# A change to a kernel

A Trainium2 kernel in raw Bass. Each change is traced through the code before it is run; then its result is given, and at the end why.

## The inputs

From the reference program:

~~~python
D_MODEL = 1024
BATCH = 1
SEQ = 256
DEPTH = 2
DEC_BATCH = 8
DEC_SEQ = 1
PAST_LEN = 2048
PAGE_SIZE = 128
N_HEADS = 4
HEAD_DIM = 64
GROUP_W = N_HEADS * HEAD_DIM
A_Q_LORA = 256
A_KV_LORA = 128
A_NOPE = 64
A_ROPE = 32
A_V = HEAD_DIM
ROPE_THETA = 10000.0
B_PATTERNS = ((128, 1), (512, 4), (2048, 16))
B_WIN_MAX = 2048
C_DK = HEAD_DIM
C_DV = HEAD_DIM
D_DK = 128
D_DV = HEAD_DIM
CHUNK = 64
Q_BLOCK = 128
D_FF = 2816
EPS = 1e-6
NEG_BIG = -1e30
MLA_SCALE = 1.0 / math.sqrt(A_NOPE + A_ROPE)
B_SCALE = 1.0 / math.sqrt(HEAD_DIM)
IN_WIDTHS = (A_Q_LORA, A_KV_LORA, A_ROPE,
             GROUP_W, GROUP_W, GROUP_W,
             N_HEADS * C_DK, N_HEADS * C_DK, N_HEADS * C_DV, N_HEADS, N_HEADS, N_HEADS * C_DV,
             N_HEADS * D_DK, N_HEADS * D_DK, N_HEADS * D_DV, N_HEADS * D_DV)
N_IN = sum(IN_WIDTHS)
kernel_name = 'hybrid_mla_dilated_mlstm_hgrn2_step'
~~~

The reference program's inputs, by name, type and shape:

~~~text
x_prompt: float32 [1, 256, 1024]
x_sample: float32 [8, 1, 1024]
cache_mla_latent: float32 [2, 160, 128, 128]
cache_mla_krope: float32 [2, 160, 128, 32]
cache_swa_k: float32 [2, 8, 2048, 4, 64]
cache_swa_v: float32 [2, 8, 2048, 4, 64]
state_mlstm_C: float32 [2, 8, 4, 64, 64]
state_mlstm_n: float32 [2, 8, 4, 64]
state_mlstm_m: float32 [2, 8, 4]
state_hgrn_S: float32 [2, 8, 4, 128, 64]
page_table: int32 [8, 16]
g_ffn1: float32 [2, 1024]
w1_gate: float32 [2, 1024, 2816]
w1_up: float32 [2, 1024, 2816]
w1_down: float32 [2, 2816, 1024]
g_mix: float32 [2, 1024]
w_in: float32 [2, 1024, 3752]
a_gq: float32 [2, 256]
a_wuq: float32 [2, 256, 384]
a_gqn: float32 [2, 64]
a_gqr: float32 [2, 32]
a_gkv: float32 [2, 128]
a_gkr: float32 [2, 32]
a_wukv: float32 [2, 128, 512]
a_gkn: float32 [2, 64]
b_gq: float32 [2, 64]
b_gk: float32 [2, 64]
c_bi: float32 [2, 4]
c_bf: float32 [2, 4]
c_gout: float32 [2, 256]
d_lb_logits: float32 [2, 512]
d_gout: float32 [2, 256]
w_out: float32 [2, 1024, 1024]
g_ffn2: float32 [2, 1024]
w2_gate: float32 [2, 1024, 2816]
w2_up: float32 [2, 1024, 2816]
w2_down: float32 [2, 2816, 1024]
~~~

## The kernel

This version passes the check below. Parts that the changes do not touch are left out, as marked.

~~~python
import concourse.bass as bass
from concourse import mybir
from contextlib import ExitStack
D_MODEL, SEQ, DEPTH, DEC, PAST, PAGE = 1024, 256, 2, 8, 2048, 128
H, HD, GW = 4, 64, 256
QL, KVL, NOPE, ROPE, DK = 256, 128, 64, 32, 128
D_FF, EPS = 2816, 1e-6
PATTERNS = ((128, 1), (512, 4), (2048, 16))
P = 128
NT = SEQ + DEC
KC = D_MODEL // P
FT = D_FF // P
BLK = 3
ROWS = (P, P, DEC)
QKW = NOPE + ROPE
PAGES = PAST // PAGE
NPAT = len(PATTERNS)
W_B, W_C, W_I, W_O = QL + KVL + ROPE, QL + KVL + ROPE + 3 * GW, QL + KVL + ROPE + 6 * GW, QL + KVL + ROPE + 6 * GW + 2 * H
W_DQ = W_O + GW
W_DF, W_DI, W_DG = W_DQ + H * DK, W_DQ + 2 * H * DK, W_DQ + 2 * H * DK + GW
N_IN = W_DG + GW
CQ, CKV, CKR, BQ, BK, BV = 0, QL, QL + KVL, W_B, W_B + GW, W_B + 2 * GW
MQ, MK, MV = W_C, W_C + GW, W_C + 2 * GW
DI, GATE = MV + GW, MV + 2 * GW
TMW = GATE + 2 * GW
SLABS = [(0, W_B, CQ), (BQ, 2 * GW, BQ), (BV, GW, BV), (MQ, 2 * GW, MQ), (MV, GW + 2 * H, MV),
         (W_O, GW, GATE), (W_DQ, H * DK, None), (W_DF, H * DK, None), (W_DI, GW, DI), (W_DG, GW, GATE + GW)]
OUT_SLABS = [(0, 3), (3, 3), (6, 2)]
NG = FT // 2
ND = KC
FFN_SLABS = NG + ND
MIX_SLABS = len(SLABS) + len(OUT_SLABS)
RING = 3
LAYER_SLABS = 2 * FFN_SLABS + MIX_SLABS
assert LAYER_SLABS % RING == 0
SLOT = 2 * KC * 2 * P
G_Q, G_KV, G_KR, G_BQ, G_BK = 0, QL, QL + KVL, QL + KVL + ROPE, QL + KVL + ROPE + HD
G_QN = G_BK + HD
G_QR, G_KN = G_QN + NOPE, G_QN + NOPE + ROPE
G_OUT = G_KN + NOPE
G_N = G_OUT + 2 * GW
LEVELS = [128, 64, 32, 16, 8, 4, 2, 1]
K_ID = 0
K_AADD = P
K_BADD = K_AADD + 3 * P
K_BMUL = K_BADD + 3 * P
K_WM = K_BMUL + 3 * P
K_LV = K_WM + 3 * P
K_SELH = K_LV + (len(LEVELS) - 1) * P
K_SELJ = K_SELH + H * P
K_COS = K_SELJ + 32
K_SIN = K_COS + BLK * ROPE // 2
K_N = K_SIN + BLK * ROPE // 2
X_MQ, X_MK, X_MV, X_DI, X_CO, X_DG, X_QD, X_F, X_K, X_I, X_LF = 0, 64, 128, 192, 256, 320, 384, 512, 640, 768, 769
X_N = 770
A_SCALE, B_SCALE, M_SCALE, D_SCALE = (NOPE + ROPE) ** -0.5, HD ** -0.5, HD ** -0.5, DK ** -0.5
X_MIN = -43.0
RING_LAT = 2 * RING - 1
K_SLOTS = 2
KR_RING = range(3, 7)
RUNS = 8
N_STORE = 8
N_PSTATE = 4
N_SSTATE = 3 * 4 + 1
N_SCRATCH = 11
QUADS = 4
CREDIT = 2
OUT_CREDIT = 3
RMAX = bass.bass_isa.ReduceOp.max
def tickets():
    out = []
    for n, (_, _, col) in enumerate(SLABS):
        if col is None:
            out += [(n, "head", h) for h in range(H)]
        else:
            out += [(n, "rows", b) for b in range(BLK)]
        if n == 4:
            out += [(n, "gate", 0), (n, "gate", 1)]
    return out
TICKETS = tickets()
NTK = len(TICKETS)
def build(nc, t):
    f32 = mybir.dt.float32
    ACT, ALU, AX = mybir.ActivationFunctionType, mybir.AluOpType, mybir.AxisListType
    MUL, ADD, SUB, MAX, MIN = ALU.mult, ALU.add, ALU.subtract, ALU.max, ALU.min
    ctx = ExitStack()
    with ctx:
        def sb(name, shape, dt=f32):
            return ctx.enter_context(nc.sbuf_tensor(name, shape, dt))
        made = {}
        def sem(name):
            if name not in made:
                made[name] = ctx.enter_context(nc.semaphore(name))
            return made[name]
# ... lines 95 to 98 left out
        TM = sb("TM", [P, BLK, TMW])
# ... lines 100 to 138 left out
        sst = sb("sst", [P, 10])
        decs = sb("decs", [P, 9, (PAGES + 1) * H])
        SB = sb("SB", [P, DEC, NPAT, H])
        jq = sb("jq", [P, 2 * 16 + 3 * 32])
        nst = sb("nst", [P, 16])
        red = sb("red", [P, 2 * HD + 1])
        HS = sb("HS", [32, 2, HD])
        vT = sb("vT", [P, 2, DEC])
        bsum = sb("bsum", [P, DEC, 2, H])
        U = sb("U", [P, 8968])
        def cut(buf, at, *shape):
            n = 1
            for d in shape:
                n *= d
            v = buf[:, at:at + n]
            if len(shape) == 1:
                return v
            names = "abcd"[:len(shape)]
            return v.rearrange("p (" + " ".join(names) + ") -> p " + " ".join(names), **dict(zip(names[1:], shape[1:])))
# ... lines 158 to 160 left out
        QT = cut(U, 0, H, SEQ)
        KT = cut(U, 1024, H, SEQ)
        pairT = cut(U, 2048, 4, 2, SEQ)
        S = cut(U, 4096, H, 3 * P)
        PT = cut(U, 5632, H, 3 * P)
        WT = cut(U, 7168, H, 3 * P)
        CGS = cut(U, 8704, H, HD + 1)
# ... lines 168 to 180 left out
        ATD = cut(U, 0, H, 3, P)
        HCD = cut(U, 2048, 2, 2 * H, HD)
        QP = [cut(U, 3072, H, SEQ), cut(hf, 0, H, SEQ)]
        KP = [cut(U, 4096, H, SEQ), cut(U, 5120, H, SEQ)]
        KE = cut(U, 5120, 2, H, DK)
        TMPD = cut(U, 6144, H, 2, P)
        DGS = cut(U, 6144, H, HD)
        E2 = cut(U, 7168, H, SEQ)
        SM = cut(U, 7168, 3, H, DK)
        sqo = cut(U, 3072, 2, 2 * H, HD)
        QD = cut(actf, 0, H, NT)
        FD = cut(actf, H * NT, H, NT)
        KD = cut(actf, 2 * H * NT, H, NT)
# ... lines 194 to 198 left out
        CG = cut(hf, 0, KC, NT)
        latU = cut(U, 0, DEC - RING_LAT, PAGES, KVL)
        def lat(b):
            if b >= RING_LAT:
                return latU[:, b - RING_LAT]
            return cut(ring[:, (FFN_SLABS + len(SLABS) + b // 2) % RING, :], (b % 2) * PAGES * KVL, PAGES, KVL)
        latT = cut(TM[:, 0, :], 0, PAGES, P)
        SQ = cut(TM[:, 1, :], 0, 4, GW)
        krT = cut(TM[:, 1, :], 4 * GW, 4 * P)
        part = cut(TM[:, 1, :], 4 * GW + 4 * P, KVL)
        rsk = decs[:, 0, :]
        num, ssq, SA, PA = (decs[:, 1 + 2 * i:3 + 2 * i, :] for i in range(4))
        VB = cut(U, 0, DEC, NPAT, GW)
        Qbc = cut(U, 6144, DEC, GW)
        SI = cut(U, 8192, X_N)
        KB = cut(hf, 0, K_SLOTS, NPAT, GW)
# ... lines 215 to 219 left out
        STC = cut(actf, 0, 16, HD)
        STD = cut(actf, 1024, 32, HD)
        OUTER = cut(actf, 3072, 32, HD)
        banks = ctx.enter_context(nc.psum_tensor("bank", [P, 8 * 512], f32))
        ps = [banks[:, 512 * i:512 * (i + 1)] for i in range(8)]
        page_pairs = [banks[:, 512 * i:512 * (i + 2)].rearrange("p (k n) -> p k n", k=2) for i in (4, 6)]
        def bank(i, rows, *shape):
            return cut(ps[i], 0, *shape)[0:rows]
# ... lines 228 to 232 left out
        def kr(b):
            w = PAGES * ROPE
            if b in KR_RING:
                return cut(ring[:, (FFN_SLABS + len(SLABS) + RING - 1) % RING, :], PAGES * KVL + (b - KR_RING[0]) * w, w)
            return {0: cut(actf, FT * NT - w, w), 1: rp[:, :, :].rearrange("p a n -> p (a n)")[:, 0:w],
                    2: sg[:, :, :].rearrange("p a n -> p (a n)")[:, 0:w], DEC - 1: cut(U, 6144, w)}[b]
        def rep(ap, at, n):
            shape = list(ap.shape)
            return ap.unsqueeze(at).broadcast_to(shape[:at] + [n] + shape[at:])
# ... lines 242 to 245 left out
        def slab_arrived(eng, l, n, more=0):
            eng.wait_ge(loaded[n % RING], (l * (LAYER_SLABS // RING) + more + (n // RING + 1)) * 32)
        def settled(eng):
            eng.sem_inc(sem("settled"), 1)
        block = ctx.enter_context(nc.Block())
        @block.sync
        def _(sp):
# ... lines 253 to 255 left out
            for j in range(RUNS):
                sp.dma_start(pidx[j * PAGES:(j + 1) * PAGES, DEPTH, :], t["page_table"].rearrange("o (b g) -> g (o b)", b=DEC),
                             allow_slow_non_contiguous=True).then_inc(sem("constants_loaded"), 16)
            for dst, name in ((cst, "constants"), (gcols, "g_col"), (lbx, "lb_col"), (cbias, "c_bias")):
# ... lines 260 to 263 left out
                def gate_up(j, n):
                    dst = ring[:, n % RING, :].rearrange("p (g c n) -> p g c n", g=2, c=KC)
                    sp.dma_start(dst[:, 0], gate[:, :, bass.ds(j * (2 * P), 2 * P)]).then_inc(loaded[n % RING], 16)
                    sp.dma_start(dst[:, 1], up[:, :, bass.ds(j * (2 * P), 2 * P)]).then_inc(loaded[n % RING], 16)
                def down_tile(m, n):
                    dst = ring[:, n % RING, 0:FT * P].rearrange("p (c n) -> p c n", c=FT)
                    for k in range(0, FT, FT // 2):
                        sp.dma_start(dst[:, k:k + FT // 2], down[:, k:k + FT // 2, bass.ds(m * P, P)])\
                            .then_inc(loaded[n % RING], 16)
# ... lines 273 to 296 left out
                def halves(src, c, w, n):
                    dst = ring[:, n % RING, 0:KC * w].rearrange("p (c n) -> p c n", c=KC)
                    for k in range(0, KC, KC // 2):
                        sp.dma_start(dst[:, k:k + KC // 2], src[:, k:k + KC // 2, c:c + w]).then_inc(loaded[n % RING], 16)
# ... lines 301 to 336 left out
            def gather_latents(b):
                pool.indirect_dma_start(lat(b).rearrange("p g c -> p (g c)"), None, lat_runs,
                                        bass.IndirectOffsetOnAxis(ap=pidx[:, DEPTH, b:b + 1], axis=0)).then_inc(pages_loaded[b], 16)
            def gather_rotary(b):
                pool.indirect_dma_start(kr(b), None, kr_runs,
                                        bass.IndirectOffsetOnAxis(ap=pidx[:, DEPTH, b:b + 1], axis=0)).then_inc(pages_loaded[b], 16)
            def shift(l, f):
                n = (PAST - 1) * GW
                for b in range(DEC // 2):
                    pool.wait_ge(sem("ffn_tiles"), l * (2 * FT) + (f * FT + 5 * b + 1 + CREDIT))
                    for x in ("k", "v"):
                        src = t[f"cache_swa_{x}"][bass.ds(l, 1)].rearrange("a b t w -> (a b) (t w)")
                        dst = t[f"s_swa_{x}"][bass.ds(l, 1)].rearrange("a b t w -> (a b) (t w)")
                        i = f * (DEC // 2) + b
                        pool.dma_start(dst[i:i + 1, 0:n].rearrange("a (q n) -> (a q) n", q=64),
                                       src[i:i + 1, GW:GW + n].rearrange("a (q n) -> (a q) n", q=64))\
                            .then_inc(sem("window_shifted"), 16)
            qd, fd, kd = (jq[:, 32 + 32 * g:64 + 32 * g] for g in range(3))
            q, k = jq[:, 0:16], jq[:, 16:32]
            def state_d_decay(l):
                pool.drain()
                pool.wait_ge(sem("state_m"), l + 1)
                pool.tensor_tensor(OUTER, rep(kd, 2, HD), rep(SI[:, X_DI:X_DI + HD], 1, 32), MUL)
                pool.tensor_tensor(STD, STD, rep(fd, 2, HD), MUL)
            def state_d_products(l):
                pool.drain()
                pool.tensor_tensor(STD, STD, OUTER, ADD)
                pool.drain()
                pool.tensor_tensor(OUTER, STD, rep(qd, 2, HD), MUL).then_inc(sem("state_d_products"), 1)
            def state_c_decay(l):
                pool.drain()
                pool.wait_ge(sem("state_exp"), l + 1)
                settled(pool)
                pool.tensor_scalar(k, k, sst[:, 8:9], M_SCALE, MUL, MUL)
                pool.tensor_scalar(cut(actf, 0, 1024), cut(actf, 0, 1024), sst[:, 7:8], None, MUL)
                pool.tensor_scalar(nst[:, :], nst[:, :], sst[:, 7:8], None, MUL)
            def state_c_products(l):
                pool.drain()
                pool.wait_ge(sem("state_d_summed"), l + 1)
                settled(pool)
                O16 = OUTER[:, 0:16, :]
                pool.tensor_tensor(O16, rep(k, 2, HD), rep(SI[:, X_MV:X_MV + HD], 1, 16), MUL)
                pool.tensor_tensor(nst[:, :], nst[:, :], k, ADD)
                pool.drain()
                pool.tensor_tensor(STC, STC, O16, ADD)
                pool.tensor_tensor(k, nst[:, :], q, MUL)
                pool.drain()
                pool.tensor_tensor(O16, STC, rep(q, 2, HD), MUL).then_inc(sem("states_updated"), 1)
# ... lines 385 to 416 left out
                def level_decays(i):
                    half = LEVELS[i]
                    n = SEQ // (2 * half)
                    mid = max(half - 1, 0)
                    for h in range(H):
                        fv, dv = (v.rearrange("p (n s) -> p n s", n=n) for v in (FD[:, h, 0:SEQ], D1v[:, h, :]))
                        last = pool.tensor_tensor(dv, fv, rep(fv[:, :, mid], 2, 2 * half), SUB)
                    last.then_inc(sem("level_diff"), 1)
# ... lines 425 to 517 left out
        def _(act):
# ... lines 519 to 525 left out
            def inverse_roots(dst, src, widths):
                for a, b, w in widths:
                    act.activation(dst[:, a:b], src[:, a:b], ACT.Ln, bias=eps[0:dst.shape[0], :], scale=1.0 / w)
                act.drain()
                lo, hi = widths[0][0], widths[-1][1]
                return act.activation(dst[:, lo:hi], dst[:, lo:hi], ACT.Exp, scale=-0.5)
            def norm(l, k):
                act.wait_ge(sem("mean_square"), l * 3 + (k + 1))
                inverse_roots(rstd, bank(6, P, NT), [(0, NT, D_MODEL)]).then_inc(sem("rstd_ready"), 1)
            def sigmoid(dst, src):
                act.activation(dst, src, ACT.Exp, scale=-1.0)
                act.drain()
                act.activation(dst, dst, ACT.Ln, bias=1.0)
                act.drain()
                return act.activation(dst, dst, ACT.Exp, scale=-1.0)
            def ffn(l, f):
                with act.Fori(0, FT // 2) as j:
                    for q in range(2):
                        act.wait_ge(sem("gate_up_out"), l * (2 * FT) + j * 2 + (f * FT + q + 1))
                        act.activation(sg[:, q, :], bank(2 * q, P, NT), ACT.Exp, scale=-1.0).then_inc(sem("gate_exp"), 1)
# ... lines 546 to 564 left out
            def softmax_exp(l, a):
                act.wait_ge(sem("scores_shifted"), l * 2 + (a + 1))
                act.activation(S[:, :, :], S[:, :, :], ACT.Exp).then_inc(sem("scores_exp"), 1)
                for h in range(H):
                    act.wait_ge(sem("probs_turned"), (l * 2 + a) * H + (h + 1))
                    act.copy(PT[:, h, :], bank(4 + h, P, 3 * P)).then_inc(sem("probs_copied"), 1)
            with act.Fori(0, DEPTH) as l:
# ... lines 572 to 650 left out
                act.activation(CG[0:H, 2, :], CG[0:H, 2, :], ACT.Ln, bias=1.0).then_inc(sem("mgate_log"), 1)
                act.wait_ge(sem("mweights"), l + 1)
                act.activation(WT[:, :, :], WT[:, :, :], ACT.Exp, scale=-1.0)
                act.activation(wd[:, :, :], wd[:, :, :], ACT.Exp, scale=-1.0)
                act.activation(emt[:, :, :], gT[:, 2:4, :], ACT.Exp, scale=-1.0).then_inc(sem("mweights_exp"), 1)
                for i, half in enumerate(LEVELS):
                    if i:
                        act.wait_ge(sem("level_ready"), l * len(LEVELS) + i)
                    act.wait_ge(sem("level_diff"), l * len(LEVELS) + (i + 1))
                    if half > 1:
                        dv, ev = (v.rearrange("p h (n r s) -> p (h n) r s", r=2, s=half) for v in (D1v, E1v))
                        act.activation(ev[:, :, 0, :], dv[:, :, 0, :], ACT.Exp, scale=-1.0)
                        act.activation(ev[:, :, 1, :], dv[:, :, 1, :], ACT.Exp).then_inc(sem("level_exp"), 1)
                    else:
                        act.activation(E1v, D1v, ACT.Exp)
                        act.activation(E2[:, :, :], D1v, ACT.Exp, scale=-1.0).then_inc(sem("level_exp"), 1)
                act.wait_ge(sem("levels_done"), l + 1)
                for h in range(H):
                    last = act.activation(E1v[:, h, :], FD[:, h, 0:SEQ], ACT.Exp, scale=-1.0, bias=FD[:, h, SEQ - 1:SEQ])
                last.then_inc(sem("end_exp"), 1)
                act.wait_ge(sem("end_turned"), l + 1)
                for i in range(2):
                    act.copy(KE[:, i], bank(6 + i, P, H, DK))
                for i in range(3):
                    last = act.copy(SM[0:DEC, i], bank(i, DEC, H, DK))
                last.then_inc(sem("end_copied"), 1)
                act.wait_ge(sem("row_squares"), l * 4 + 3)
                inverse_roots(rs, st, [(0, 16, HD)]).then_inc(sem("row_roots"), 1)
                for i in range(4):
                    act.wait_ge(sem("mixed_out"), l * 4 + (i + 1))
                    act.copy(o_T[:, 4 + i, 0:SEQ], bank(4 + i, P, SEQ)).then_inc(sem("mixed_turned"), 1)
                act.wait_ge(sem("rows_stored"), (l + 1) * 16 * N_STORE)
                def copy_pages(b, c):
                    act.wait_ge(sem("lat_turned"), (l * DEC + b) * 4 + (c + 1))
                    act.copy(latT[:, 4 * c:4 * c + 4, :], bank(c % 2, P, 4, P)).then_inc(sem("lat_copied"), 1)
                def roots(b):
                    act.wait_ge(sem("page_taken"), (l * DEC + b + 1) * PAGES)
                    inverse_roots(rsk, ssq[:, b % 2, :], [(0, PAGES * H, NOPE)]).then_inc(sem("page_roots"), 1)
                def exps(b):
                    act.wait_ge(sem("latent_shifted"), l * DEC + (b + 1))
                    act.activation(PA[:, b % 2, :], SA[:, b % 2, :], ACT.Exp, scale=A_SCALE).then_inc(sem("latent_exp"), 1)
                    if b == 3:
                        act.wait_ge(sem("state_m"), l + 1)
                        act.activation(sst[:, 7:10], sst[:, 4:7], ACT.Exp).then_inc(sem("state_exp"), 1)
                copy_pages(0, 0)
                for b in range(DEC):
                    for c in range(4):
                        if c < 3:
                            copy_pages(b, c + 1)
                        elif b + 1 < DEC:
                            copy_pages(b + 1, 0)
                        if c == 2:
                            act.wait_ge(sem("kr_turned"), l * DEC + (b + 1))
                            act.copy(krT, bank(2, P, 4 * P)).then_inc(sem("kr_copied"), 1)
                        for g in range(4 * c, 4 * c + 4, 2):
                            n = (l * DEC + b) * PAGES + g
                            act.wait_ge(sem("page_out"), n + 2)
                            act.activation(SQ[:, g % 4:g % 4 + 2, :], page_pairs[g // 2 % 2][:, :, 0:GW], ACT.Square)\
                                .then_inc(sem("page_squared"), 2)
                        if b and c == 0:
                            roots(b - 1)
                        if b > 1 and c == 1:
                            exps(b - 2)
                roots(DEC - 1)
                exps(DEC - 2)
                exps(DEC - 1)
                act.wait_ge(sem("oA_out"), l + 1)
                for i in range(2):
                    last = act.copy(o_T[:, i, :], bank(4 + i, P, NT))
                last.then_inc(sem("oA_copied"), 1)
                for i in range(4):
                    act.wait_ge(sem("q_spread"), l * 4 + (i + 1))
                    last = act.copy(Qbc[:, 2 * i:2 * i + 2, :], bank(i, P, 2, GW))
                last.then_inc(sem("q_spread_copied"), 1)
                act.wait_ge(sem("vnew_turned"), l + 1)
                act.copy(wmx[:, 1, :], bank(6, P, DEC * H))
                act.copy(vT[:, :, :], bank(7, P, 2, DEC)).then_inc(sem("vnew_copied"), 1)
                act.wait_ge(sem("row_squares"), l * 4 + 4)
                inverse_roots(rs[0:32], st[0:32], [(0, 2, HD)]).then_inc(sem("row_roots"), 1)
                act.wait_ge(sem("states_turned"), l + 1)
                for g in range(2):
                    for h in range(H):
                        src = cut(ps[4 + g], 0, DEC, H)[0:HD, :, h]
                        last = act.copy(o_T[HD * (h % 2):HD * (h % 2) + HD, 4 + 2 * g + h // 2, SEQ:NT], src)
                last.then_inc(sem("states_copied"), 1)
                act.wait_ge(sem("window_shifted_max"), l + 1)
                act.activation(SB[:, :, :, :], SB[:, :, :, :], ACT.Exp, scale=B_SCALE)
                act.activation(wmx[:, 3, :], wmx[:, 3, :], ACT.Exp, scale=B_SCALE).then_inc(sem("window_exp"), 1)
                norm(l, 2)
                ffn(l, 1)
            for b in range(BLK):
                for g in range(2):
                    i = 2 * b + g
                    act.wait_ge(sem("y_out"), i + 1)
                    act.copy(xin[0:ROWS[b], b, g * 512:g * 512 + 512], bank(i, ROWS[b], 512)).then_inc(sem("y_turned"), 1)
        @block.vector
        def _(dve):
# ... lines 748 to 759 left out
            last.then_inc(sem("page_runs_ready"), 1)
            dve.tensor_reduce(lbt[:, 0, :], lbx[:, :, :].rearrange("p l h -> p h l"), AX.X, MAX)
            dve.drain()
            dve.tensor_tensor(lbs[:, :, H:2 * H], lbx[:, :, :], rep(lbt[:, 0, :], 1, DEPTH), SUB).then_inc(sem("lb_shifted"), 1)
            dve.wait_ge(sem("lb_exp"), 1)
            dve.tensor_reduce(lbt[:, 0, :], lbs[:, :, 0:H].rearrange("p l h -> p h l"), AX.X, ADD)
            dve.drain()
            dve.reciprocal(lbt[:, 1, :], lbt[:, 0, :])
# ... lines 768 to 784 left out
            def norm(l, k):
                dve.wait_ge(sem("rstd_ready"), l * 3 + (k + 1))
                for c in range(KC):
                    dve.scalar_tensor_tensor(h_T[:, c, :], x_T[:, c, :], gcol[:, k * KC + c:k * KC + c + 1], rstd[:, :],
                                             MUL, MUL).then_inc(sem("h_ready"), 1)
            def ffn(l, f):
                with dve.Fori(0, FT // 2) as j:
                    for q in range(2):
                        dve.wait_ge(sem("gate_exp"), l * (2 * FT) + j * 2 + (f * FT + q + 1))
                        dve.tensor_scalar(sg[:, q, :], sg[:, q, :], 1.0, None, ADD)
                        dve.drain()
                        dve.reciprocal(sg[:, q, :], sg[:, q, :])
                        dve.drain()
                        dve.tensor_tensor(sg[:, q, :], sg[:, q, :], bank(2 * q, P, NT), MUL)
                        dve.drain()
                        dve.tensor_tensor(act_T[:, bass.ds(j * 2 + q, 1), :].rearrange("p a t -> p (a t)"), sg[:, q, :],
                                          bank(2 * q + 1, P, NT), MUL).then_inc(sem("ffn_tiles"), 1)
            def stream(l, k, factor):
                for m in range(KC):
                    dve.wait_ge(sem("stream_out"), l * (3 * KC) + (k * KC + m + 1 + OUT_CREDIT))
                    dve.scalar_tensor_tensor(x_T[:, m, :], bank(4 + m % 2, P, NT), factor, x_T[:, m, :], MUL, ADD)\
                        .then_inc(sem("stream_added"), 1)
                    dve.drain()
                    dve.tensor_tensor(sqx[:, :] if m else ssum[:, :], x_T[:, m, :], x_T[:, m, :], MUL)
                    dve.drain()
                    if m:
                        last = dve.tensor_tensor(ssum[:, :], ssum[:, :], sqx[:, :], ADD)
                last.then_inc(sem("squares_ready"), 1)
            def gain(at, w, *reps):
                g = gains[:, at:at + w]
                for n in reversed(reps):
                    g = rep(g, 1, n)
                return g
            def rope(x, c, s, tmp):
                dve.tensor_tensor(tmp[0], x[0], c, MUL)
                dve.tensor_tensor(tmp[1], x[1], s, MUL)
                dve.tensor_tensor(tmp[2], x[0], s, MUL)
                dve.tensor_tensor(tmp[3], x[1], c, MUL)
                dve.drain()
                dve.tensor_tensor(x[0], tmp[0], tmp[1], SUB)
                return dve.tensor_tensor(x[1], tmp[2], tmp[3], ADD)
            def softmax(l, a, scale, mask, times):
# ... lines 827 to 832 left out
                for i in range(2):
                    dve.tensor_reduce(mxs[:, i, :], tiles[i], AX.X, MAX)
                dve.drain()
                for i in range(2):
# ... lines 837 to 842 left out
                for i in range(2):
                    dve.tensor_reduce(mxs[:, i, :], tiles[i], AX.X, ADD)
                dve.drain()
                dve.reciprocal(mxs[:, :, :], mxs[:, :, :])
# ... lines 847 to 850 left out
            def latent_rows(l):
# ... lines 852 to 854 left out
                dve.drain()
                dve.tensor_reduce(st[:, 0:3], sq1[:, :, CQ:CKV], AX.X, ADD)
                dve.tensor_reduce(st[:, 3:6], sq1[:, :, CKV:CKR], AX.X, ADD)
                dve.tensor_reduce(st[:, 6:9], sq1[:, :, CKR:BQ], AX.X, ADD)
                dve.tensor_reduce(st[:, 9:33].rearrange("p (b g) -> p b g", b=BLK),
                                  sq1[:, :, BQ:BV].rearrange("p b (g d) -> p b g d", d=HD), AX.X, ADD)\
                    .then_inc(sem("row_squares"), 1)
                dve.wait_ge(sem("row_roots"), l * 4 + 1)
# ... lines 863 to 876 left out
            def latent_qk(l):
# ... lines 878 to 881 left out
                for at, v in ((0, sq2[:, :, :, 0:NOPE]), (12, sq2[:, :, :, NOPE:]), (24, sq3)):
                    last = dve.tensor_reduce(st[:, at:at + 12].rearrange("p (b h) -> p b h", b=BLK), v, AX.X, ADD)
                last.then_inc(sem("row_squares"), 1)
                dve.wait_ge(sem("row_roots"), l * 4 + 2)
# ... lines 886 to 902 left out
                dve.drain()
                dve.tensor_reduce(nst1[:, 0, :], qk[s], AX.X, ADD)
                dve.drain()
                dve.tensor_tensor(nsm[:, 0], rep(nst1[:, 0, :], 1, DEC), rep(ident[s, 0:DEC], 2, H), MUL)\
                    .then_inc(sem("qk_final"), 1)
            def output_gates(l):
                dve.wait_ge(sem("w_in_copied"), (l + 1) * NTK)
                dve.tensor_scalar(E1g, TM[:, :, GATE:TMW], X_MIN, None, MAX).then_inc(sem("gates_bounded"), 1)
                dve.wait_ge(sem("gates_sigmoid"), l + 1)
                dve.tensor_copy(TM[:, :, GATE:GATE + GW], E1g[:, :, 0:GW])
                dve.tensor_tensor(TM[:, :, GATE + GW:], TM[:, :, GATE + GW:], E1g[:, :, GW:], MUL)
                dve.drain()
                dve.tensor_tensor(TM[:, :, GATE:], TM[:, :, GATE:], gain(G_OUT, 2 * GW, BLK), MUL)
            def mlstm(l):
                dve.wait_ge(sem("w_in_out"), (l + 1) * NTK)
                r = slice(0, H)
                T = slice(0, SEQ)
# ... lines 920 to 1010 left out
            def hgrn(l):
# ... lines 1012 to 1028 left out
                dve.drain()
                dve.tensor_reduce(st[:, 0:16].rearrange("p (b h) -> p b h", b=2), sqo, AX.X, ADD).then_inc(sem("row_squares"), 1)
                dve.wait_ge(sem("row_roots"), l * 4 + 3)
                dve.tensor_tensor(HCD, HCD, rep(rs[:, 0:16].rearrange("p (b h) -> p b h", b=2), 3, HD), MUL)
# ... lines 1033 to 1035 left out
            def context(l, b):
                dve.wait_ge(sem("ctx_out"), l * DEC + (b + 1))
                t0, t1 = (cut(dtmp[:, i, :], 0, H) for i in range(2))
                new = PA[:, b % 2, PAGES * H:]
                dve.tensor_tensor(t0, ps[3][:, 132:136], new, ADD)
                dve.tensor_scalar(t1, new, latn[:, SEQ + b:SEQ + b + 1], None, MUL)
                dve.drain()
                dve.reciprocal(t0, t0)
                dve.tensor_tensor(t1, t1, ps[3][:, 128:132], ADD)
                dve.drain()
                dve.tensor_tensor(ctxT[:, :, SEQ + b], t1, t0, MUL).then_inc(sem("ctx_done"), 1)
            def take_values(l, b):
                dve.wait_ge(sem("values_out"), l * DEC + (b + 1))
                dve.tensor_copy(part, ps[3][:, 0:KVL]).then_inc(sem("values_taken"), 1)
            def latent_scores(l, b):
                K = PAGES * H
                dve.wait_ge(sem("page_roots"), l * DEC + (b + 1))
                dve.tensor_tensor(SA[:, b % 2, 0:K], num[:, b % 2, 0:K], rsk[:, 0:K], MUL)
                dve.drain()
                dve.wait_ge(sem("kr_scores"), l * DEC + (b + 1))
                dve.tensor_tensor(SA[:, b % 2, 0:K], SA[:, b % 2, 0:K], ps[2][:, 0:K], ADD).then_inc(sem("kr_taken"), 1)
                dve.drain()
                dve.tensor_reduce(lmx[:, 0, :], SA[:, b % 2, 0:K].rearrange("p (g h) -> p h g", h=H), AX.X, MAX)\
                    .then_inc(sem("latent_max"), 1)
            def latent_shift(l, b):
                K = PAGES * H
                dve.wait_ge(sem("latent_max_all"), l * DEC + (b + 1))
                new = nsA[:, b * H:b * H + H]
                dve.tensor_tensor(lmx[:, 2, :], lmx[:, 1, :], new, MAX)
                dve.drain()
                dve.tensor_tensor(SA[:, b % 2, K:], new, lmx[:, 2, :], SUB)
                sv = SA[:, b % 2, 0:K].rearrange("p (g h) -> p g h", h=H)
                dve.tensor_tensor(sv, sv, rep(lmx[:, 2, :], 1, PAGES), SUB).then_inc(sem("latent_shifted"), 1)
            def latent_sum(l, b):
                dve.wait_ge(sem("latent_exp"), l * DEC + (b + 1))
                dve.tensor_reduce(lsum[:, :], PA[:, b % 2, 0:PAGES * H].rearrange("p (g h) -> p h g", h=H), AX.X, ADD)\
                    .then_inc(sem("latent_summed"), 1)
            def latent_samples(l):
                dve.memset(ps[3][:, 0:KVL], 0.0).then_inc(sem("values_cleared"), 1)
                for b in range(DEC):
                    for g in range(0, PAGES, 2):
                        n = (l * DEC + b) * PAGES + g
                        c = GW + b * H
                        dve.wait_ge(sem("page_squared"), n + 2)
                        dve.tensor_reduce(ssq[:, b % 2, g * H:g * H + 2 * H], SQ[:, g % 4:g % 4 + 2, :].rearrange(
                            "p k (h d) -> p (k h) d", h=H), AX.X, ADD)
                        dve.tensor_copy(num[:, b % 2, g * H:g * H + 2 * H].rearrange("p (k h) -> p k h", k=2),
                                        page_pairs[g // 2 % 2][:, :, c:c + H]).then_inc(sem("page_taken"), 2)
                        if g == 2:
                            if b > 1:
                                latent_shift(l, b - 2)
                            if b:
                                latent_scores(l, b - 1)
                        if g == 4 and b > 2:
                            context(l, b - 3)
                        if g == 6 and b > 1:
                            latent_sum(l, b - 2)
                        if g == 12 and b > 1:
                            take_values(l, b - 2)
                    if b == 2:
                        dve.wait_ge(sem("state_loaded"), (l + 1) * 16 * 20)
                        for j in range(4):
                            r = slice(32 * j, 32 * j + 32)
                            dve.tensor_copy(jq[r, 0:32].rearrange("p (g k) -> p g k", g=2),
                                             SI[r, 0:2 * HD].rearrange("p (g k) -> p g k", g=2)[:, :, 16 * j:16 * j + 16])
                            dve.tensor_copy(jq[r, 32:128].rearrange("p (g k) -> p g k", g=3),
                                             SI[r, X_QD:X_I].rearrange("p (g k) -> p g k", g=3)[:, :, 32 * j:32 * j + 32])
                        dve.tensor_tensor(sst[:, 2:3], sst[:, 0:1], SI[:, X_LF:X_LF + 1], ADD)
                        dve.drain()
                        dve.tensor_tensor(sst[:, 3:4], sst[:, 2:3], SI[:, X_I:X_I + 1], MAX)
                        dve.drain()
                        dve.tensor_tensor(sst[:, 4:5], sst[:, 2:3], sst[:, 3:4], SUB)
                        dve.tensor_tensor(sst[:, 5:6], SI[:, X_I:X_I + 1], sst[:, 3:4], SUB)
                        dve.tensor_scalar(sst[:, 6:7], sst[:, 3:4], -1.0, None, MUL).then_inc(sem("state_m"), 1)
                    if b == 5:
                        dve.wait_ge(sem("state_d_products"), l + 1)
                        dve.tensor_reduce(red[:, HD + 1:], OUTER.rearrange("p k v -> p v k"), AX.X, ADD)\
                            .then_inc(sem("state_d_summed"), 1)
                    if b == 7:
                        dve.wait_ge(sem("states_updated"), l + 1)
                        dve.tensor_reduce(red[:, 0:HD], OUTER[:, 0:16, :].rearrange("p k v -> p v k"), AX.X, ADD)
                        dve.tensor_reduce(red[:, HD:HD + 1], jq[:, 16:32], AX.X, ADD).then_inc(sem("states_summed"), 1)
                latent_shift(l, DEC - 2)
                latent_scores(l, DEC - 1)
                context(l, DEC - 3)
                latent_sum(l, DEC - 2)
                take_values(l, DEC - 2)
                context(l, DEC - 2)
                latent_shift(l, DEC - 1)
                latent_sum(l, DEC - 1)
                take_values(l, DEC - 1)
                context(l, DEC - 1)
            def spread(l):
                s = slice(0, DEC)
                dve.tensor_tensor(qm[s], rep(TM[s, 2, BQ:BQ + GW], 1, DEC), rep(ident[s, 0:DEC], 2, GW), MUL)
                dve.tensor_tensor(prod[s, 0, :], TM[s, 2, BQ:BQ + GW], TM[s, 2, BK:BK + GW], MUL)
                dve.drain()
                dve.tensor_reduce(nst1[:, 1, :], prod[s, 0, :].rearrange("p (h d) -> p h d", h=H), AX.X, ADD)
                dve.drain()
                dve.tensor_tensor(nsm[:, 1], rep(nst1[:, 1, :], 1, DEC), rep(ident[s, 0:DEC], 2, H), MUL)\
                    .then_inc(sem("q_masked"), 1)
            def states(l):
# ... lines 1138 to 1151 left out
                dve.drain()
                dve.tensor_reduce(st[r, 0:2], red[r, 0:2 * HD].rearrange("p (g d) -> p g d", g=2), AX.X, ADD)\
                    .then_inc(sem("row_squares"), 1)
                dve.wait_ge(sem("row_roots"), l * 4 + 4)
# ... lines 1156 to 1159 left out
            def windows(l):
                dve.wait_ge(sem("q_spread_copied"), l + 1)
                settled(dve)
                for b in range(DEC):
# ... lines 1164 to 1167 left out
                    dve.drain()
                    dve.tensor_reduce(SB[:, b], prod.rearrange("p i (h d) -> p i h d", h=H), AX.X, ADD)
                dve.drain()
                dve.wait_ge(sem("vnew_copied"), l + 1)
                dve.memset(ps[7], 0.0).then_inc(sem("window_cleared"), 1)
                def w(i):
                    return wmx[:, i, :].rearrange("p (b h) -> p b h", h=H)
                over_keys = SB[:, :, :, :].rearrange("p b i h -> p b h i")
                dve.tensor_reduce(w(0), over_keys, AX.X, MAX).then_inc(sem("window_max"), 1)
                dve.wait_ge(sem("window_max_all"), l + 1)
                dve.tensor_tensor(wmx[:, 2, :], wmx[:, 2, :], wmx[:, 1, :], MAX)
# ... lines 1179 to 1182 left out
                dve.tensor_scalar(wmx[:, 3, :], wmx[:, 3, :], float(NPAT), None, MUL)
                dve.tensor_reduce(w(4), over_keys, AX.X, ADD).then_inc(sem("window_summed"), 1)
                dve.wait_ge(sem("window_sum_out"), l + 1)
                dve.tensor_tensor(wmx[:, 5, :], ps[6][:, 0:DEC * H], wmx[:, 3, :], ADD)
# ... lines 1187 to 1233 left out
        def _(pe):
            def turn(out, src, rows):
                return pe.transpose(out, src, ident[0:rows, 0:rows])
# ... lines 1237 to 1243 left out
            def norm(l, k):
                pe.wait_ge(sem("squares_ready"), l * 3 + (k + 1))
                pe.matmul(bank(6, P, NT), ones[:, 0:P], ssum[:, :], start=True, stop=True).then_inc(sem("mean_square"), 1)
# ... lines 1247 to 1249 left out
                def gate_up(j, n, more):
                    slab_arrived(pe, l, n, more)
                    w = ring[:, n % RING, :].rearrange("p (g c n) -> p g c n", g=2, c=KC)
                    for q in range(2):
                        pe.wait_ge(sem("ffn_tiles"), l * (2 * FT) + j * 2 + (f * FT + q + 1))
                        for g in range(2):
                            for c in range(KC):
                                last = pe.matmul(bank(2 * q + g, P, NT), w[:, g, c, q * P:(q + 1) * P], h_T[:, c, :],
                                                 start=(c == 0), stop=(c == KC - 1))
                        last.then_inc(sem("gate_up_out"), 1)
# ... lines 1260 to 1274 left out
            def project(l, first, last_slab):
                for n in range(first, last_slab):
                    slab_arrived(pe, l, FFN_SLABS + n)
                    w = SLABS[n][1]
                    W = ring[:, (FFN_SLABS + n) % RING, 0:KC * w].rearrange("p (c n) -> p c n", c=KC)
# ... lines 1280 to 1302 left out
            def latent_up(l):
                pe.wait_ge(sem("rows_final"), l + 1)
                for b in range(BLK):
                    for i, c in enumerate((CQ, CQ + P, CKV)):
                        last = turn(bank(4 + i, P, NT)[:, b * P:b * P + ROWS[b]], TM[0:ROWS[b], b, c:c + P], ROWS[b])
                last.then_inc(sem("down_turned"), 1)
# ... lines 1309 to 1339 left out
            def turn_pairs(l):
                pe.wait_ge(sem("u_copied"), l + 1)
                for i, c in enumerate((BQ, BK, MQ, MK)):
                    for g in range(2):
                        for b in range(2):
                            last = turn(bank(4 + i, P, 2, SEQ)[:, g, b * P:(b + 1) * P], TM[:, b, c + g * P:c + (g + 1) * P], P)
                last.then_inc(sem("pairs_turned"), 1)
# ... lines 1347 to 1421 left out
                def v(b, h):
                    return TM[:, b, DI + h * HD:DI + (h + 1) * HD]
# ... lines 1424 to 1448 left out
            def values(l, b):
                pe.wait_ge(sem("latent_summed"), l * DEC + (b + 1))
                if b:
                    pe.wait_ge(sem("values_taken"), l * DEC + b)
                else:
                    pe.wait_ge(sem("values_cleared"), l + 1)
                for g in range(PAGES):
                    r = 32 * (g % QUADS)
                    last = pe.matmul(ps[3][r:r + H, 0:KVL], PA[:, b % 2, g * H:(g + 1) * H], lat(b)[:, g, :],
                                     start=(g < QUADS), stop=(g >= PAGES - QUADS))
                last.then_inc(sem("values_out"), 1)
            def value_sum(l, b):
                if b:
                    pe.wait_ge(sem("ctx_done"), l * DEC + b)
                pe.wait_ge(sem("values_taken"), l * DEC + (b + 1))
                pe.matmul(ps[3][:, 128:132], part, cst[:, K_SELJ:K_SELJ + H], start=True, stop=True)
                pe.matmul(ps[3][:, 132:136], ones[:, 0:P], lsum[:, :], start=True, stop=True).then_inc(sem("ctx_out"), 1)
            def latent_samples(l):
                pe.wait_ge(sem("mixed_turned"), (l + 1) * 4)
                def turn_pages(b, c):
                    if c == 0:
                        pe.wait_ge(pages_loaded[b], (l + 1) * 32)
                    if b:
                        pe.wait_ge(sem("lat_copied"), (l * DEC + b) * 4 + (c - 1))
                    elif c >= 2:
                        pe.wait_ge(sem("lat_copied"), l * (DEC * 4) + (c - 1))
                    for g in range(4):
                        last = turn(bank(c % 2, P, 4, P)[:, g, :], lat(b)[:, 4 * c + g, :], P)
                    last.then_inc(sem("lat_turned"), 1)
                def rotary_scores(b):
                    pe.wait_ge(sem("kr_copied"), l * DEC + (b + 1))
                    for j in range(4):
                        last = pe.matmul(cut(ps[2], 16 * j, 4, H), krT[:, j * P:(j + 1) * P], qrb[:, b], start=True, stop=True)
                    last.then_inc(sem("kr_scores"), 1)
                turn_pages(0, 0)
                for b in range(DEC):
                    for c in range(4):
                        if c < 3:
                            turn_pages(b, c + 1)
                        elif b + 1 < DEC:
                            turn_pages(b + 1, 0)
                        if c == 2:
                            if b:
                                pe.wait_ge(sem("kr_taken"), l * DEC + b)
                            for j in range(4):
                                last = turn(bank(2, P, 4, P)[:, j, :], kr(b)[:, j * P:(j + 1) * P], P)
                            last.then_inc(sem("kr_turned"), 1)
                        if c == 3 and b > 1:
                            values(l, b - 2)
                        if c == 0 and b > 2:
                            value_sum(l, b - 3)
                        pe.wait_ge(sem("lat_copied"), (l * DEC + b) * 4 + (c + 1))
                        for g in range(4 * c, 4 * c + 4):
                            n = (l * DEC + b) * PAGES + g
                            if g % 2 == 0 and (b or g >= 4):
                                pe.wait_ge(sem("page_taken"), n - 2)
                            pe.matmul(bank(4 + g % 4, P, GW + DEC * H), latT[:, g, :], wuk[:, :], start=True, stop=True)\
                                .then_inc(sem("page_out"), 1)
                        if c == 3:
                            rotary_scores(b)
                value_sum(l, DEC - 3)
                for b in (DEC - 2, DEC - 1):
                    values(l, b)
                    value_sum(l, b)
                pe.wait_ge(sem("ctx_done"), (l + 1) * DEC)
                for h in range(H):
                    last = pe.matmul(bank(4 + h // 2, P, NT)[HD * (h % 2):HD * (h % 2) + HD, :], wukv[:, h, NOPE:], ctxT[:, h, :],
                                     start=True, stop=True)
                last.then_inc(sem("oA_out"), 1)
            def samples(l):
                s = slice(0, DEC)
                pe.wait_ge(sem("q_masked"), l + 1)
                for i in range(4):
                    pe.matmul(bank(i, P, 2, GW), ones[s, 0:P], qm[s, 2 * i:2 * i + 2, :], start=True, stop=True)\
                        .then_inc(sem("q_spread"), 1)
                pe.matmul(bank(6, P, DEC, H), ones[s, 0:P], nsm[:, 1], start=True, stop=True)
                for g in range(2):
                    last = turn(bank(7, P, 2, DEC)[:, g, :], TM[s, 2, BV + g * P:BV + (g + 1) * P], DEC)
                last.then_inc(sem("vnew_turned"), 1)
                pe.wait_ge(sem("oA_copied"), l + 1)
                pe.wait_ge(sem("states_summed"), l + 1)
                pe.matmul(bank(5, 32, 2 * HD + 1), cst[:, K_SELJ:K_SELJ + 32], red[:, :], start=True, stop=True)\
                    .then_inc(sem("red_out"), 1)
                pe.wait_ge(sem("heads_ready"), l + 1)
                settled(pe)
                for g in range(2):
                    last = turn(bank(4 + g, HD, 32), HS[:, g, :], 32)
                last.then_inc(sem("states_turned"), 1)
                pe.wait_ge(sem("window_summed"), l + 1)
                pe.matmul(bank(6, P, DEC * H), ones[:, 0:P], wmx[:, 4, :], start=True, stop=True).then_inc(sem("window_sum_out"), 1)
                pe.wait_ge(sem("window_v_loaded"), (l + 1) * DEC * NPAT * 16)
                pe.wait_ge(sem("window_probs"), l + 1)
                pe.wait_ge(sem("window_cleared"), l + 1)
# ... lines 1542 to 1596 left out
def program(nc, tensors):
    build(nc, tensors)
# ... lines 1599 to 1606 left out
    def put(at, m):
        for i, (a, b) in enumerate(tiles):
            out[:, at + i * P:at + (i + 1) * P] = m[a * P:(a + 1) * P, b * P:(b + 1) * P]
# ... lines 1610 to 1630 left out
def kernel(**x):
# ... lines 1632 to 1640 left out
    for k in ("cache_swa_k", "cache_swa_v"):
        ins[k] = a[k].reshape(DEPTH, DEC, PAST, GW)
    ins["page_table"] = a["page_table"].reshape(1, DEC * PAGES)
    ins["gains"] = np.concatenate([a[k] for k in ("a_gq", "a_gkv", "a_gkr", "b_gq", "b_gk", "a_gqn", "a_gqr", "a_gkn",
                                                  "c_gout", "d_gout")], axis=1)
# ... lines 1646 to 1651 left out
    t = {k: nc.dram_tensor("in_" + k, v.shape, mybir.dt.from_np(v.dtype), kind="ExternalInput").ap() for k, v in ins.items()}
# ... lines 1653 to 1658 left out
    for k, shape in outs.items():
        t[k] = nc.dram_tensor("out_" + k, shape, f32, kind="ExternalOutput").ap()
    t["scratch"] = nc.dram_tensor("scratch", (DEPTH, DEC, H, X_N), f32, kind="Internal").ap()
# ... lines 1662 to 1675 left out
~~~

## The check

Each version is built for the chip and then run in the instruction-level simulator with its race detector on. The run must end, and the outputs must be finite and agree with the reference within bounds. A version can fail by a data race, a semaphore race, a deadlock, NaN or inf, wrong values, a read of memory that it has not written, or a refusal by the build. The simulator fills memory that was never written with NaN and refuses most reads of bytes that still belong to an earlier tile. The race detector takes semaphore waits and drains, with what follows from them, as order. Queue order serves between TensorE's matmuls and transposes, except in the row-tile case below; on another engine it does not order a compute instruction's write after an earlier compute instruction's read, whatever the distance. It also counts as data races, when nothing orders them, two engines on one PSUM bank and 32-partition quadrant, reads included; two matmuls from different row tiles of one tiling mode into one bank and quadrant; and two Pool instructions in which different Q7 cores both read or both write the same 16 partitions, the cores being counted from each operand's start partition. A wait on an engine's compute instruction covers its earlier compute instructions. Most reads of SBUF or PSUM bytes last written under another tensor's name are refused, padding included.

## Change 1, to the kernel above

~~~diff
--- before.py
+++ after.py
@@ -684,7 +684,7 @@
                     act.wait_ge(sem("lat_turned"), (l * DEC + b) * 4 + (c + 1))
                     act.copy(latT[:, 4 * c:4 * c + 4, :], bank(c % 2, P, 4, P)).then_inc(sem("lat_copied"), 1)
                 def roots(b):
-                    act.wait_ge(sem("page_taken"), (l * DEC + b + 1) * PAGES)
+                    act.wait_ge(sem("page_summed"), (l * DEC + b + 1) * PAGES)
                     inverse_roots(rsk, ssq[:, b % 2, :], [(0, PAGES * H, NOPE)]).then_inc(sem("page_roots"), 1)
                 def exps(b):
                     act.wait_ge(sem("latent_shifted"), l * DEC + (b + 1))
@@ -705,8 +705,13 @@
                         for g in range(4 * c, 4 * c + 4, 2):
                             n = (l * DEC + b) * PAGES + g
                             act.wait_ge(sem("page_out"), n + 2)
+                            if b or g >= 4:
+                                act.wait_ge(sem("page_summed"), n - 2)
                             act.activation(SQ[:, g % 4:g % 4 + 2, :], page_pairs[g // 2 % 2][:, :, 0:GW], ACT.Square)\
                                 .then_inc(sem("page_squared"), 2)
+                            u = GW + b * H
+                            act.copy(num[:, b % 2, g * H:g * H + 2 * H].rearrange("p (k h) -> p k h", k=2),
+                                     page_pairs[g // 2 % 2][:, :, u:u + H]).then_inc(sem("page_taken"), 2)
                         if b and c == 0:
                             roots(b - 1)
                         if b > 1 and c == 1:
@@ -1070,17 +1075,15 @@
                 dve.wait_ge(sem("latent_exp"), l * DEC + (b + 1))
                 dve.tensor_reduce(lsum[:, :], PA[:, b % 2, 0:PAGES * H].rearrange("p (g h) -> p h g", h=H), AX.X, ADD)\
                     .then_inc(sem("latent_summed"), 1)
+            def page_sums(l, b, g):
+                dve.wait_ge(sem("page_squared"), (l * DEC + b) * PAGES + g + 2)
+                dve.tensor_reduce(ssq[:, b % 2, g * H:g * H + 2 * H], SQ[:, g % 4:g % 4 + 2, :].rearrange(
+                    "p k (h d) -> p (k h) d", h=H), AX.X, ADD).then_inc(sem("page_summed"), 2)
             def latent_samples(l):
                 dve.memset(ps[3][:, 0:KVL], 0.0).then_inc(sem("values_cleared"), 1)
                 for b in range(DEC):
                     for g in range(0, PAGES, 2):
-                        n = (l * DEC + b) * PAGES + g
-                        c = GW + b * H
-                        dve.wait_ge(sem("page_squared"), n + 2)
-                        dve.tensor_reduce(ssq[:, b % 2, g * H:g * H + 2 * H], SQ[:, g % 4:g % 4 + 2, :].rearrange(
-                            "p k (h d) -> p (k h) d", h=H), AX.X, ADD)
-                        dve.tensor_copy(num[:, b % 2, g * H:g * H + 2 * H].rearrange("p (k h) -> p k h", k=2),
-                                        page_pairs[g // 2 % 2][:, :, c:c + H]).then_inc(sem("page_taken"), 2)
+                        page_sums(l, b, g)
                         if g == 2:
                             if b > 1:
                                 latent_shift(l, b - 2)
~~~

### Trace

1. The hunks in order.
   - ACT `roots`: the wait moves from `page_taken` to a new semaphore `page_summed`, with the same value.
   - ACT page loop: a wait `page_summed >= n - 2` is added except for b=0, g<4. After the Square, `act.copy` reads PSUM banks 4-7 (`page_pairs`), columns u:u+4, writes `num[:, b % 2, ...]` and increments `page_taken` by 2. A local `u` is introduced.
   - DVE: `page_sums` holds the old wait and reduce, and now increments `page_summed` by 2. The `tensor_copy` into `num` and its `page_taken` increment are removed. The locals `n` and `c` vanish there.

2. Shapes and legality of the new copy. `page_pairs[i]` is [P, 2, 512]. For b=0 the columns are 256:260, and for b=7 they are 284:288, inside the GW + DEC*H = 288 columns that PE writes. The destination for g=14 is elements 56:64, reshaped to [P, 2, 4], inside 68. Both sides are fp32, and ScalarE may read PSUM and write SBUF. The old DVE copy took the same columns under the name `c`, so the data is the same. The names `n` and `c` have no later use in the DVE `latent_samples`: the b == 2 block uses only `j` and `r`.

3. Counts. Per layer ACT raises `page_taken` by 2 for 8 pairs in each of 8 samples, 128 in all. DVE raises `page_summed` by 128 the same way. PE waits `page_taken >= n - 2` with n = (l*8+b)*16+g. For l=0, b=0, g=4 that is 2 (pair 0 taken). For b=3, g=0, n=48 and the wait is 46, which is pair (2,12), the last user of banks 4 and 5. For b=7, g=14, n=126 and the wait is 124, pair (7,10) on banks 6 and 7. For l=1, b=0, g=4, n=132 and the wait is 130. Each semaphore has one printed incrementing engine, so no other printed increment can meet the wait.

4. Can PE overwrite a bank while the Square still reads it? PE waits only on the copy's increment. The copy follows the Square on ACT, and a wait on an engine's compute instruction covers its earlier compute instructions. Both readers of the bank are therefore finished. DVE no longer touches banks 4-7 here, which removes an engine from the bank × quadrant pairing that the Trainium skill (PSUM) says must be guarded.

5. Can Square overwrite SQ before DVE has summed it? Slots are g % 4, so pair g reuses the slots of pair g-4. Pair g-4 leaves `page_summed` at n-4+2 = n-2, exactly the added wait. At l=0, b=1, g=0: n=16, wait 14, pair (0,12), same slots 0-1. Pairs b=0, g=0 and 2 carry no wait. Within the layer no earlier pair has used their slots, and for l=1 ACT has passed that layer's `row_squares` waits, raised by DVE after all its layer-0 sums. Without the added line this hazard would be open, since `page_taken` no longer speaks for DVE; the line `act.wait_ge(sem("page_summed"), n - 2)` closes it.

6. Is `num` complete when DVE reads it? `latent_scores(b)` waits `page_roots >= l*DEC + b + 1`. `roots(b)` is issued at (b+1, c=0), or after the loop for b=7, behind all eight copies of sample b. Its final Exp's increment covers those copies.

7. Can ACT write `num[b % 2]` for sample b+2 while DVE still reads sample b? The read is in `latent_scores(b)`, run at (b+1, g=2). ACT's first write for b+2 is behind `page_summed >= (b+2)*16 - 2`, reached by DVE's sum of pair (b+1, 12), which comes after that read. For b=0: the write at b=2, g=0 waits for 30; the read comes after count 20 and before 22. Ordered. The write after ACT's own earlier write travels the same loop: DVE had waited `page_roots`. At l=1 the layer-0 reads are behind the `row_squares` waits.

8. Does `roots` see complete `ssq`? It waits for (b+1)*16 on `page_summed`, raised by the reduces themselves. DVE rewriting `ssq[b % 2]` for b+2 follows its `page_roots` wait for b. ACT rewriting `rsk` in `roots(b)` follows sums through (b,14), which are after `latent_scores(b-1)` at (b,2).

9. Does the new ACT wait close a cycle? Middle trip b=4.
   - ACT pairs 0 and 2 need sums (3,12) and (3,14). The second is after `take_values(1)`, whose `values_out` comes from PE at (3, c=3), behind `latent_summed` from (3, g=6). All are earlier work.
   - ACT then runs `roots(3)`. DVE does sums (4,0) and (4,2), `latent_shift(2)`, then `latent_scores(3)`, which wants `page_roots` and `kr_scores`, both already issued ahead.
   - ACT pairs 4 and 6 need only sums (4,0) and (4,2), so `exps(2)` is reached. It feeds `latent_sum(2)` at g=6.
   - ACT pair 8 needs sum (4,4); pair 10 needs sum (4,6), after `context(1)`, fed by PE `value_sum(1)` at (4, c=0).
   - Pair 12 needs sum (4,8), after `latent_sum(2)`, already fed.

   The old code had the same dependence through PE, since `page_out` stood behind DVE's `page_taken`. No new cycle appears. At b=5, DVE stops after its sum of pair 14 for `state_d_products`; ACT may run pairs (6,0) and (6,2), whose waits are on (5,12) and (5,14). `exps(3)`, which feeds Pool's `state_exp`, was already passed at (5, c=1).

10. What did PE learn from DVE's old `page_taken` that it now learns later? The `ps[3]` writes have their own waits. `values(b-2)` waits `latent_summed`, raised after `context(b-3)` has read `ps[3]`; `value_sum` waits `values_taken` and `ctx_done`. Bank 2 is guarded by `kr_taken` and `kr_copied`. After the loop the bank 4 and 5 matmuls wait for `ctx_done` at (l+1)*DEC, behind `page_roots`, behind the last ACT copies.

11. Does DVE lose order between its own accesses? The old increment sat on the copy directly after the reduce. The new one sits on the reduce, at the same point before the g-specific calls. The loop DVE → ACT → `page_squared` → DVE replaces the one through PE and lags no further. `latent_scores` and `latent_shift` keep their drains.

12. Unseen parts: lines 385 to 416, 425 to 517 and the left-out ACT lines could hold another user of `page_taken` or of a name `u`. No printed line does, and the verdict does not rest on them.

13. Weighing: no fault was found in the printed code. The riskiest new access is ACT's write of `num` for b+2 against DVE's read in `latent_scores(b)`, closed by the added `page_summed` wait for n - 2. The next is the SQ slot reuse, closed by the same line. The forecast is a pass, with leftover risk in unseen users of `page_taken`.

Verdict before the run: it passes the check (chance of passing: 88 in 100).

### Result

The version passed the check. It also gave the right result on a Trainium2 chip.

## Why change 1 passed

A near version failed with a data race:

~~~text
PsumBankConflict: PSUM bank conflict (core 0): DVE READ(bank) and the earlier Activation READ(bank) both use PSUM bank 4, partitions 0-31, and nothing orders them: the earlier instruction is Activation instruction #191 and engine DVE is only synchronized with Activation instructions through #189.
Prior Instruction I-2980 : ACT Activation out=[dt.float32@TM_set+2720:[[8160, 128], [1, 512]]] in=[dt.float32@bank_set+2048:[[4096, 128], [512, 2], [1, 256]], 0, 1, 0] func=ActivationFunctionType.Square  update:S[page_squared]+=2
[cut]
~~~

From that version to this one:

~~~diff
--- before.py
+++ after.py
@@ -710,4 +710,7 @@
                             act.activation(SQ[:, g % 4:g % 4 + 2, :], page_pairs[g // 2 % 2][:, :, 0:GW], ACT.Square)\
                                 .then_inc(sem("page_squared"), 2)
+                            u = GW + b * H
+                            act.copy(num[:, b % 2, g * H:g * H + 2 * H].rearrange("p (k h) -> p k h", k=2),
+                                     page_pairs[g // 2 % 2][:, :, u:u + H]).then_inc(sem("page_taken"), 2)
                         if b and c == 0:
                             roots(b - 1)
@@ -1081,11 +1084,5 @@
                 for b in range(DEC):
                     for g in range(0, PAGES, 2):
-                        n = (l * DEC + b) * PAGES + g
-                        c = GW + b * H
-                        dve.wait_ge(sem("page_out"), n + 2)
-                        dve.tensor_copy(num[:, b % 2, g * H:g * H + 2 * H].rearrange("p (k h) -> p k h", k=2),
-                                        page_pairs[g // 2 % 2][:, :, c:c + H]).then_inc(sem("page_taken"), 2)
-                        if g:
-                            page_sums(l, b, g - 2)
+                        page_sums(l, b, g)
                         if g == 2:
                             if b > 1:
@@ -1099,5 +1096,4 @@
                         if g == 12 and b > 1:
                             take_values(l, b - 2)
-                    page_sums(l, b, PAGES - 2)
                     if b == 2:
                         dve.wait_ge(sem("state_loaded"), (l + 1) * 16 * 20)
@@ -1510,5 +1506,4 @@
                             if g % 2 == 0 and (b or g >= 4):
                                 pe.wait_ge(sem("page_taken"), n - 2)
-                                pe.wait_ge(sem("page_squared"), n - 2)
                             pe.matmul(bank(4 + g % 4, P, GW + DEC * H), latT[:, g, :], wuk[:, :], start=True, stop=True)\
                                 .then_inc(sem("page_out"), 1)
~~~

The change could most easily have broken at PSUM banks 4-7, where each page pair has two readers: the Square on columns 0:GW and the copy into `num` on columns u:u+H. Here both sit on ACT, the copy directly behind the Square, so no second engine reads the bank. PE's `pe.wait_ge(sem("page_taken"), n - 2)` then guards the overwrite, because the copy's increment also covers the earlier Square.

The near version left the copy on DVE behind `dve.wait_ge(sem("page_out"), n + 2)`. That wait orders DVE after PE and what PE had waited for, not after ACT's Square of the same pair, so DVE's read and that Square of the same bank were unordered. The message names exactly that: a DVE read and the Activation Square, reading bank 4 and raising `page_squared`. Reads count: the check says so, and the Trainium skill (PSUM) lists ScalarE-read with VectorE-read as a collision, whatever the columns.

The other risk is SQ slot reuse, since `page_taken` no longer speaks for DVE's reduce. `act.wait_ge(sem("page_summed"), n - 2)` waits for the sum of pair g-4, the slots' last user. The same wait orders the rewriting of `num` for b+2 after `latent_scores(b)`.

The trace in hindsight. The forecast was right. Step 4 decided it: it noted that DVE leaves banks 4-7 and that PE's wait on the copy covers the Square; step 5 closed SQ reuse. Step 3's counts recompute: 128 per layer, waits 2, 46, 124 and 130.

Step 9 holds in "The second is after `take_values(1)`": at b=3, g=12 calls `take_values(l, b - 2)` after sum (3,12) and before (3,14), and "behind `latent_summed` from (3, g=6)" also holds. 

Step 12 left open other users of `page_taken` in the left-out lines; the pass settles that doubt for the simulator, and the deadlock doubt of step 9.

To carry over. When a PSUM reader moves between engines, check that two readers on different engines of one bank and 32-partition quadrant are ordered by waits or drains, with what follows from them, reads included, and that the semaphore freeing each buffer is raised by that buffer's last reader, by a later compute instruction of that reader's engine, by or behind a drain of that engine, or behind a wait for any of these.
